# A change to a kernel

A Trainium2 kernel in raw Bass. Each change is traced through the code before it is run; then its result is given, and at the end why.

## The inputs

From the reference program:

~~~python
D_MODEL = 1024
BATCH = 1
SEQ = 256
DEPTH = 2
N_BRANCH = 4
BRANCH_W = 256
GM_GROUPS = 4
GM_CHUNK = 128
GM_GD = BRANCH_W // GM_GROUPS
POOL_WINDOWS = (2, 4, 8, 16)
POOL_GD = BRANCH_W // len(POOL_WINDOWS)
ATT_HEADS = 4
ATT_HD = BRANCH_W // ATT_HEADS
IDX_HEADS = 4
IDX_HD = 32
TOPK_MAX = 256
Q_BLOCK = 128
REL_BUCKETS = 32
REL_MAX_DIST = 128
CONV_K = 31
D_FF = 2816
EPS = 1e-6
IN_SIZES = (2 * BRANCH_W, BRANCH_W, BRANCH_W, BRANCH_W, BRANCH_W, IDX_HEADS * IDX_HD, IDX_HD, IDX_HEADS, 2 * BRANCH_W, N_BRANCH * D_MODEL)
IN_COLS = 2 * BRANCH_W + 4 * BRANCH_W + IDX_HEADS * IDX_HD + IDX_HD + IDX_HEADS + 2 * BRANCH_W + N_BRANCH * D_MODEL
HEAD_DIM = 64
ROPE_DIM = HEAD_DIM // 4
ROPE_THETA = 500000.0
NEG_INF = -1e30
RMS_EPS = 1e-6
NSA_HEADS = 4
NSA_CMP_LEN = 32
NSA_CMP_STRIDE = 16
NSA_CMP_HIDDEN = 128
NSA_SEL_LEN = 64
NSA_SEL_TOPK = 16
NSA_WINDOW = 512
NSA_FORCE_SCORE = 1e4
DIL_PATTERNS = ((128, 1), (512, 4), (2048, 16))
DIL_HEADS_PER_GROUP = 2
def setup_inputs(seed=0):
    out = dict(first_inputs(seed))
    for name, value in second_inputs(seed + 1).items():
        if name != "x":
            out[name + "_2"] = value
    return out
def setup_inputs(seed=0):
    import zlib
    import numpy as np
    out = dict(_drawn_inputs(seed))
    spreads = {}
    factors = {'gm_v_g': 3.156,
     'conv_b': 2.726,
     'conv_ln_b': 4.887,
     'ada_b_2': 5.201,
     'norm_g_2': 6.042,
     'nsa_cmp_pe_2': 8.0,
     'nsa_cmp_w1_2': 2.702,
     'fox_f_bias_2': 3.029}
    for name, (base, spread) in spreads.items():
        noise = np.random.default_rng([zlib.crc32(name.encode()), seed]).standard_normal(out[name].shape)
        drawn = base * np.exp(spread * noise) if base else spread * noise
        out[name] = jnp.asarray(drawn.astype(out[name].dtype))
    for name, factor in factors.items():
        out[name] = (out[name] * factor).astype(out[name].dtype)
    return out
~~~

## The kernel

This version passes the check below. Parts that the changes do not touch are left out, as marked.

~~~python
from contextlib import ExitStack
from dataclasses import dataclass
import numpy as np
import concourse.bass as bass
from concourse import mybir
F32 = mybir.dt.float32
F32R = mybir.dt.float32r
ALU = mybir.AluOpType
ACT = mybir.ActivationFunctionType
AX = mybir.AxisListType
P = 128
D = 1024
C = D // P
T = 256
FF = 2816
NG = FF // T
DEPTH = 2
HR, LR = 4, 5
# ... lines 19 to 23 left out
CAUSAL = P + T
SPAN = ((0, P), (P, T))
V_GATE, V_U, CONV_A, CONV_G, U_GATE, POOL_U, IDX_U, Q_U, K_U, GATES1, BR1, OUT1 = 0, 1, 2, 3, 4, 5, 6, 7, 8, 9, 25, 29
COLS1 = [(256, 256), (1280, 256), (1700, 256), (1956, 256), (0, 256), (512, 256), (1536, 160), (768, 256), (1024, 256)]
COLS1 += [(2212 + 256 * i, 256) for i in range(16)]
VU_N, WI_COLS = T + 4, 1696
# ... lines 30 to 37 left out
GROUPS2 = ["d0", "d1", "d2", "s0", "w0", "s1", "w1", "f0", "f1", "f2"]
ROPED = [DQK_U, DQK_U + 1, DQK_U + 2, KV_U, NQ_U]
SIDE2 = {4: ["lf"], 5: ["rope4", "lfb"], 6: ["rope5"], 7: ["rope6"],
         8: ["rope7", "qk d0"], 9: ["dup", "rope8", "qk d1"], 10: ["qk d2", "ke"], 12: ["fox"], 13: ["tr d0", "hid"],
         14: ["pv d0", "tr d1", "hidt"], 15: ["w2", "pv d1", "tr d2", "cqk"], 16: ["pv d2", "ctr", "qk s0"], 17: ["qk w0"],
         18: ["tr s0", "qk s1"], 19: ["cpv 0", "pv s0", "tr w0", "qk w1"], 20: ["pv w0", "tr s1", "qk f0"],
# ... lines 44 to 54 stand in the diff
    block: int
    l: int
    kind: str
    @property
    def base(self):
        return UNITS * self.index
    @property
    def key(self):
        return f"{self.block}{self.l}{self.kind}"
    @property
    def before(self):
        return STAGES[self.index - 1].key if self.index else "setup"
STAGES = [Stage(3 * (DEPTH * (b - 1) + l) + k, b, l, kind) for b in (1, 2) for l in range(DEPTH) for k, kind in enumerate(("f1", "m", "f2"))]
ADA_BODIES = {"10f1": range(3, 10), "10f2": range(2, 10), "11f1": range(2, 9), "11f2": range(2, 9), "20f1": range(2, 9)}
def ada_first(key):
    total = 0
    for k, bodies in ADA_BODIES.items():
        if k == key:
            break
        total += len(bodies)
    return total
# ... lines 76 to 102 left out
    def done(self, who, what):
        names = self.order.setdefault(who, {})
        assert (self.stage, what) not in names, (self.stage, what)
        names[self.stage, what] = len(names) + 1
        self.newest[who] = what, self.stage
        return 1
    def at(self, who, what, stage=None):
        return 1 if self.known is None else self.known[who][stage or self.stage, what]
# ... lines 111 to 116 left out
def program(nc, known, i, out):
    m = Counts(known)
    at, done = m.at, m.done
    with ExitStack() as ctx:
# ... lines 121 to 124 left out
        with nc.sbuf_tensor("raw", [P, LR, SLOT], F32) as raw:
# ... lines 126 to 147 left out
        ident = place("shared", P)
        tri = place("shared", T)
        causal = place("shared", CAUSAL)
# ... lines 151 to 168 left out
        CA = P1[:, 0:2, 0:T]
        SG = P1[:, 2:4, 0:T]
# ... lines 171 to 179 left out
        CH = place("block1", 2, 30 + T)
# ... lines 181 to 183 left out
        QKI = WS.rearrange("p g t -> p (g t)").rearrange("p (a t) -> p a t", a=2)
        WST = place("block1", 4, P)
        PW = place("block1", 2, 64)
        RC = place("block1", 2, T)
# ... lines 188 to 192 left out
        QT, KT, VT, VG = (T8[:, 2 * k:2 * k + 2, :] for k in range(4))
# ... lines 194 to 197 left out
        HN = G[:, 8:16, :].rearrange("p (u a) t -> p u (a t)", u=2)
# ... lines 199 to 208 left out
        NQ = place("block2", 2, T)
# ... lines 210 to 213 left out
        DQK = place("block2", 6, T)
# ... lines 215 to 248 left out
        ps = ctx.enter_context(nc.psum_tensor("ps", [P, 8, 512], F32))
        g_dram = nc.dram_tensor("bias_by_distance", [4, 512], F32, kind="Internal").ap()
        rows_dram = nc.dram_tensor("gain_rows", [DEPTH, 72, P], F32, kind="Internal").ap()
        raw_ready = [sem(f"raw_ready{k}") for k in range(LR)]
        hi_ready = sem("hi_ready")
        lo_ready = sem("lo_ready")
        unit_used = sem("unit_used")
# ... lines 256 to 258 left out
        const_in = sem("const_in")
# ... lines 260 to 270 left out
        pe_done, act_done, dve_done, pool_done = sem("pe_done"), sem("act_done"), sem("dve_done"), sem("pool_done")
# ... lines 272 to 287 left out
        def _(sp):
# ... lines 289 to 308 left out
            def out_part(w, j):
                view = w.rearrange("(c p) n -> p c n", p=P)
                return [(lambda s, h=h: raw[:, s, 1024 * h:1024 * h + 1024].rearrange("p (c n) -> p c n", n=512),
                         view[:, 4 * (j // 2) + 2 * h:4 * (j // 2) + 2 * h + 2, 512 * (j % 2):512 * (j % 2) + 512]) for h in range(2)]
# ... lines 313 to 323 left out
            def first_unit():
                w = i["ffn1_w_gu"][0].rearrange("(c p) (k f) -> p c k f", p=P, k=2)
                dst = raw[:, 0, 0:2048].rearrange("p (c k n) -> p c k n", c=4, k=2)
# ... lines 327 to 388 left out
            for t in range(2):
                for h in range(2):
                    part = slice(512 * h, 512 * h + 512)
# ... lines 392 to 395 left out
        def _(pool):
# ... lines 397 to 400 left out
            def inverse_root(what, dst, src):
                pool.wait_ge(dve_done, at("dve", what.replace("r", "v", 1)))
                nc.gpsimd.tensor_tensor(dst, src, neg_half[:, 0:src.shape[1]], ALU.pow).then_inc(pool_done, done("pool", what))
# ... lines 404 to 410 left out
            def load_post(s):
                if s.block == 1:
                    src = i[{"f1": "ffn1_post_g", "m": "mix_post_g", "f2": "ffn2_post_g"}[s.kind]][s.l]
                else:
                    src = gain_row(s.l, 3 + ("f1", "m", "f2").index(s.kind))
                pool.dma_start(row_post, src.partition_broadcast(P)).then_inc(post_in, 16)
            def load_pre(k):
                if k == len(STAGES):
                    src = i["final_norm_g_2"]
                else:
                    s = STAGES[k]
                    if s.block == 1:
                        src = i[{"f1": "ffn1_pre_g", "m": "mix_pre_g", "f2": "ffn2_pre_g"}[s.kind]][s.l]
                    else:
                        src = gain_row(s.l, ("f1", "m", "f2").index(s.kind))
                pool.dma_start(row_pre, src.partition_broadcast(P)).then_inc(pre_in, 16)
            def load_shift(k):
                if k < len(STAGES) and STAGES[k].block == 2:
                    s = STAGES[k]
                    pool.dma_start(row_shift, gain_row(s.l, 6 + ("f1", "m", "f2").index(s.kind)).partition_broadcast(P)).then_inc(shift_in, 16)
            def load_vrow(block, l):
                def rows(dst, src):
                    pool.dma_start(dst, src).then_inc(vrow_in, 16)
# ... lines 434 to 441 left out
            def load_ada(a):
                l, k = a // 18, a % 18
                w = i["ada_w_2"][l].rearrange("(c p) n -> p c n", p=P)
                for h in range(2):
                    if a:
                        g = next((key, g) for key in ADA_BODIES for g in ADA_BODIES[key] if ada_at(key, g) == a - 1)
                        pool.wait_ge(dve_done, at("dve", f"ada {a - 1} {4 * h + 3}", g[0]))
                    pool.dma_start(ADW[:, 4 * h:4 * h + 4, :], w[:, 4 * h:4 * h + 4, 512 * k:512 * k + 512]).then_inc(ada_in[h], 16)
# ... lines 450 to 456 left out
            def ffn(s):
                norm_tile(s.before, 1)
                m.stage = s.key
                if s.index == 0:
                    pool.wait_ge(bias_out, 16)
# ... lines 462 to 473 stand in the diff
                        else:
                            pool.wait_ge(pe_done, at("pe", "vec0", "setup"))
# ... lines 476 to 482 left out
                        nc.gpsimd.memset(CH[:, :, 0:30], 0.0).then_inc(pool_done, done("pool", "pads"))
# ... lines 484 to 491 left out
                else:
# ... lines 493 to 497 left out
                    else:
                        if s.block == 1:
                            pool.wait_ge(act_done, at("act", "vec", "11f1"))
                            for dst, src in ((DM.rearrange("p a b -> p (a b)"), i["dilated"]), (ROPE.rearrange("p a b -> p (a b)"), i["rope"]),
                                             (SWAP, i["swap"]), (DUP.rearrange("p a b -> p (a b)"), i["dup"]),
                                             (CMK.rearrange("p a b -> p (a b)"), i["cmp_add"]), (CMB.rearrange("p a b -> p (a b)"), i["cmp_keep"])):
                                small(dst, src)
# ... lines 505 to 511 stand in the diff
                    if a is not None and a + 1 < 18 * DEPTH:
                        if g + 1 in ADA_BODIES[s.key]:
                            load_ada(a + 1)
                if s.key in ADA_BODIES:
                    pool.wait_ge(dve_done, at("dve", f"ada {ada_first(s.key) + len(ADA_BODIES[s.key]) - 1} 7"))
# ... lines 517 to 524 left out
            def mix(s):
                norm_tile(s.before, 1)
                m.stage = s.key
                for u in range(OUT1):
# ... lines 529 to 539 left out
                    if s.block == 1 and u in (BR1 + 1, BR1 + 2):
                        k = u - BR1
                        for b in range(4):
                            pair = slice(2 * b, 2 * b + 2)
                            pool.wait_ge(dve_done, at("dve", f"gated {k}" if b == 3 else f"gated {k} {b}"))
# ... lines 545 to 548 left out
                    if s.block == 2 and u == BR2 + 1:
                        for b in range(4):
                            pair = slice(2 * b, 2 * b + 2)
                            pool.wait_ge(dve_done, at("dve", "gated 2" if b == 3 else f"gated 2 {b}"))
# ... lines 553 to 557 left out
                pool.wait_ge(dve_done, at("dve", "yl 3"))
                load_pre(s.index + 1)
                load_shift(s.index + 1)
                following = STAGES[s.index + 1].key
                if following in ADA_BODIES:
                    load_ada(ada_first(following))
# ... lines 564 to 569 left out
            for dst, src in ((onehot[0:32], i["onehot"]), (WI.rearrange("p a b -> p (a b)")[0:32, 0:4], i["rel_bias"]),
                             (vrow[0:8], i["c_2"].rearrange("a (c p) -> (a c) p", p=P)), (flip, i["flip"])):
                pool.dma_start(dst, src).then_inc(early_const_in, 16)
# ... lines 573 to 582 stand in the diff
                (mix if s.kind == "m" else ffn)(s)
            norm_tile(STAGES[-1].key, 1)
        def split_pieces(s, u, slot, dst):
            raw_slot = (s.base + u) % LR
            if s.kind == "m" and s.block == 1 and u == IDX_U:
                a, b = dst[:, slot, 0:2048].rearrange("p (c n) -> p c n", n=T), idx_raw.rearrange("p (c n) -> p c n", n=160)
# ... lines 589 to 591 left out
            if s.kind == "m" and s.block == 1 and u == V_U:
                n = 8 * VU_N
            if s.kind == "m" and s.block == 2 and u == VG_U:
# ... lines 595 to 599 left out
        def _(act):
            def split_hi(s, u):
                n = s.base + u
                act.wait_ge(raw_ready[n % LR], 32 * (n // LR + 1))
                if n >= HR:
                    act.wait_ge(unit_used, n - HR + 1)
                for dst, src in split_pieces(s, u, n % HR, hi):
                    last = nc.scalar.activation(dst, src, ACT.Copy)
                last.then_inc(hi_ready, 1)
            def settle():
                act.wait_ge(act_done, at("act", *m.newest["act"]))
            def unit_out(s, u):
                act.wait_ge(unit_used, s.base + u + 1)
# ... lines 613 to 617 left out
            def root(name, bank, o=0):
                act.wait_ge(pe_done, at("pe", name + " stat"))
                nc.scalar.activation(rms[:, 0, :], ps[:, bank, o:o + T], ACT.Sqrt, bias=eps).then_inc(act_done, done("act", name + " root"))
# ... lines 621 to 635 left out
            def normed(s, t):
                m.stage = s.key if s else "setup"
                scale = 32.0 if STAGES[s.index + 1 if s else 0].block == 1 else 1.0
                for a in range(2):
                    act.wait_ge(pe_done, at("pe", f"tn {t} {a}"))
                    turned = ps[:, 4 + 2 * t + a, :].rearrange("p (c k) -> p c k", c=4)
                    nc.scalar.activation(NH[:, 4 * a:4 * a + 4, tile_of(t)], turned, ACT.Copy, scale=scale).then_inc(act_done, done("act", f"nh {t} {a}"))
# ... lines 643 to 648 left out
            def hidden(g, t):
                act.wait_ge(pe_done, at("pe", f"tr {g} {t}"))
                k = 2 * (g % 2)
                nc.scalar.activation(BH[:, k:k + 2, tile_of(t)], ps[:, 2 + t, 0:T].rearrange("p (a k) -> p a k", a=2), ACT.Copy)\
                    .then_inc(act_done, done("act", f"bh {g} {t}"))
            def ffn(s):
                p = STAGES[s.index - 1] if s.index else None
                if s.index == 0:
                    split_hi(s, 1)
                    act.wait_ge(pe_done, at("pe", "vec0", "setup"))
                    nc.scalar.activation(vec0, ps[:, 2, 0:8], ACT.Copy).then_inc(act_done, done("act", "vec0"))
                    act.wait_ge(pe_done, at("pe", "bias rows", "setup"))
                    nc.scalar.activation(bias_rows[0:4], ps[0:4, 3, :], ACT.Copy).then_inc(act_done, done("act", "bias rows"))
# ... lines 662 to 672 left out
                hidden(0, 0)
# ... lines 674 to 676 left out
                if s.index == 0:
                    for h in (3, 0, 1, 2):
                        act.wait_ge(pe_done, at("pe", f"TB {h}"))
# ... lines 680 to 687 stand in the diff
                split_hi(s, 7)
                for g in range(2, NG - 1):
                    split_hi(s, unit_a(g + 1))
                    if g == VEC_BODY and vec_of(s):
                        n = vec_of(s)[2]
                        act.wait_ge(pe_done, at("pe", "vec"))
                        nc.scalar.activation(vec[:, 0:n], ps[:, 3, 0:n], ACT.Copy).then_inc(act_done, done("act", "vec"))
                    if g == ROWS_BODY and rows_of(s) is not None:
                        act.wait_ge(pe_done, at("pe", "gain rows"))
                        nc.scalar.activation(vrow[0:72, :], ps[0:72, 3, 0:P], ACT.Copy).then_inc(act_done, done("act", "gain rows"))
# ... lines 698 to 717 left out
                else:
# ... lines 719 to 722 left out
                    for h in range(2):
                        part = slice(512 * h, 512 * h + 512)
# ... lines 725 to 740 left out
            def heads_out(name, chunk):
                act.wait_ge(pe_done, at("pe", f"pv {name}"))
                nc.scalar.activation(BH[:, chunk, :], ps[:, 7, 0:T], ACT.Copy).then_inc(act_done, done("act", f"bh {chunk}"))
            def evac1(s, u):
                if u < BR1:
                    unit_out(s, u)
                bank = ps[:, u % 3, :]
# ... lines 748 to 751 left out
                elif u == POOL_U:
                    act.wait_ge(pool_done, at("pool", "pads", m.stage[:2] + "f1"))
# ... lines 754 to 758 left out
                elif u in (Q_U, K_U, IDX_U):
                    dst = {Q_U: QT, K_U: KT, IDX_U: QKI}[u]
                    ins = nc.scalar.activation(dst, bank.rearrange("p (a t) -> p a t", a=2), ACT.Copy)
                elif u == CONV_G:
                    ins = nc.scalar.activation(SG, ps[:, 4, :].rearrange("p (t c) -> p t c", t=2), ACT.Sigmoid)
                elif u < BR1:
                    k = 2 * (u - GATES1)
                    ins = nc.scalar.activation(G[:, k:k + 2, :], bank.rearrange("p (a t) -> p a t", a=2), ACT.Sigmoid)
                else:
                    return
                ins.then_inc(act_done, done("act", f"ev {u}"))
            def side1(s, work):
# ... lines 771 to 777 stand in the diff
                elif work == "pool1":
                    act.wait_ge(pe_done, at("pe", "pw"))
                    act.wait_ge(dve_done, at("dve", "bl b0"))
                    for c in range(2):
                        ins = nc.scalar.activation(BT[:, c, :], ps[:, 3, T * c:T * c + T], ACT.Copy, scale=vec[:, V1_PS + c:V1_PS + c + 1])
                    ins.then_inc(act_done, done("act", "b1"))
                    act.wait_ge(act_done, at("act", "b1"))
                    nc.scalar.activation(BH[:, 2:4, :], BT, ACT.Copy).then_inc(act_done, done("act", "bh b1"))
                elif work[:3] == "idx":
# ... lines 787 to 794 left out
                elif work == "ln1":
                    act.wait_ge(dve_done, at("dve", "xc"))
                    act.wait_ge(dve_done, at("dve", "bl b1"))
# ... lines 798 to 800 left out
                elif work == "ln3":
                    act.wait_ge(dve_done, at("dve", "lnx"))
# ... lines 803 to 807 left out
                    nc.scalar.activation(BH[:, 6:8, :], BT, ACT.Copy).then_inc(act_done, done("act", "bh b3"))
# ... lines 809 to 812 left out
            def evac2(s, u):
                if u < BR2 and u not in (W1_U, W1_U + 1):
                    unit_out(s, u)
                bank = ps[:, u % 3, :]
# ... lines 817 to 829 left out
                elif u == DVF_U:
                    for t in range(2):
                        src = ps[:, 2 + t, :]
# ... lines 833 to 904 left out
            def gated_parts(pairs):
                for b in pairs:
                    act.wait_ge(dve_done, at("dve", f"y {b}"))
                    nc.scalar.activation(NH[:, 2 * b:2 * b + 2, :], T8[:, 2 * b:2 * b + 2, :], ACT.Copy).then_inc(act_done, done("act", f"yh {b}"))
# ... lines 909 to 936 left out
            nc.scalar.activation(hi[:, 0, 0:1024], raw[:, 0, 0:1024], ACT.Copy).then_inc(act_done, done("act", "hi first"))
            act.wait_ge(raw_ready[0], 32)
            nc.scalar.activation(hi[:, 0, 1024:2048], raw[:, 0, 1024:2048], ACT.Copy).then_inc(hi_ready, 1)
# ... lines 940 to 943 left out
        def _(dve):
# ... lines 945 to 950 left out
            def split_lo(s, u):
                n = s.base + u
                dve.wait_ge(hi_ready, n + 1)
                for (dst, src), (part, _) in zip(split_pieces(s, u, n % LR, lo), split_pieces(s, u, n % HR, hi)):
                    last = nc.vector.tensor_tensor(dst, src, part.bitcast(F32), ALU.subtract)
                last.then_inc(lo_ready, 1)
# ... lines 957 to 963 stand in the diff
                else:
                    last.then_inc(dve_done, done("dve", "lo half"))
            def tile_out(s, t, h):
                if t == 1 and out_units(s)[h] is not None:
                    dve.wait_ge(unit_used, s.base + out_units(s)[h] + 1)
                else:
                    dve.wait_ge(pe_done, at("pe", f"out {t} {h}", s.key))
            def products(s, t):
# ... lines 972 to 975 left out
                for h in range(2):
# ... lines 977 to 980 left out
                    dst, row = HN[:, t, 512 * h:512 * h + 512], row_post[:, 512 * h:512 * h + 512]
# ... lines 982 to 1007 left out
            def last_tile(s):
                m.stage = s.key
                dve.wait_ge(post_in, 16 * (s.index + 1))
                for h in range(2):
                    part = slice(512 * h, 512 * h + 512)
                    tile_out(s, 1, h)
                    nc.vector.tensor_tensor(HN[:, 1, part], out_bank(1, h), row_post[:, part], ALU.mult).then_inc(dve_done, done("dve", f"hg 1 {h}"))
                    mine(f"hg 1 {h}")
                    nc.vector.tensor_tensor(X[:, 1, part], HN[:, 1, part], X[:, 1, part], ALU.add).then_inc(dve_done, done("dve", f"x 1 {h}"))
# ... lines 1017 to 1022 left out
            def norm(s, t, halves=range(2)):
# ... lines 1024 to 1030 left out
                for a in halves:
                    part = parts[a]
# ... lines 1033 to 1039 left out
            def normed_rest(s, t, halves=range(2)):
                m.stage = s.key if s else "setup"
                scale = 32.0 if STAGES[s.index + 1 if s else 0].block == 1 else 1.0
                for a in halves:
                    turned = ps[:, 4 + 2 * t + a, :].rearrange("p (c k) -> p c k", c=4)
                    dve.wait_ge(act_done, at("act", f"nh {t} {a}"))
                    dst = slice(4 * a, 4 * a + 4)
                    nc.vector.scalar_tensor_tensor(out=NL[:, dst, tile_of(t)], in0=turned, scalar=scale, in1=NH[:, dst, tile_of(t)].bitcast(F32),
                                                   op0=ALU.mult, op1=ALU.subtract).then_inc(dve_done, done("dve", f"nl {t} {a}"))
# ... lines 1049 to 1061 left out
            def hidden_rest(g, t):
                dve.wait_ge(act_done, at("act", f"bh {g} {t}"))
                k = 2 * (g % 2)
                nc.vector.tensor_tensor(BL[:, k:k + 2, tile_of(t)], ps[:, 2 + t, 0:T].rearrange("p (a k) -> p a k", a=2),
                                        BH[:, k:k + 2, tile_of(t)].bitcast(F32), ALU.subtract).then_inc(dve_done, done("dve", f"bl {g} {t}"))
# ... lines 1067 to 1097 left out
            def ffn(s):
                p = STAGES[s.index - 1] if s.index else None
                if s.index == 0:
# ... lines 1101 to 1103 left out
                    split_lo(s, 3)
# ... lines 1105 to 1109 left out
                normed_rest(p, 1)
                m.stage = s.key
                hidden_rest(0, 0)
                gate_times_up(1, 0)
# ... lines 1114 to 1121 stand in the diff
                split_lo(s, 7)
                if s.index == 0:
                    dve.wait_ge(act_done, at("act", "cond"))
                for g in range(2, NG - 1):
# ... lines 1126 to 1128 left out
                    split_lo(s, unit_a(g + 1))
# ... lines 1130 to 1142 left out
                split_lo(s, unit_d(g))
                gate_times_up(g, 0)
                hidden_rest(g, 0)
                if s.index + 1 < len(STAGES):
                    split_lo(STAGES[s.index + 1], 0)
                products(s, 0)
                new_x(s, 0)
                m.stage = s.key
                gate_times_up(g, 1)
                if s.index + 1 < len(STAGES):
# ... lines 1153 to 1165 stand in the diff
                    last_tile(s)
            def inverse_root(name, v, plus, r, root, step):
                dve.wait_ge(act_done, at("act", name + " root"))
                nc.vector.reciprocal(r, root).then_inc(dve_done, done("dve", name + " recip"))
                mine(name + " recip")
                nc.vector.scalar_tensor_tensor(out=step, in0=v, scalar=plus, in1=r, op0=ALU.add, op1=ALU.mult).then_inc(dve_done, done("dve", name + " vr"))
                mine(name + " vr")
# ... lines 1173 to 1206 left out
            def heads_rest(chunk):
                dve.wait_ge(act_done, at("act", f"bh {chunk}"))
                nc.vector.tensor_tensor(BL[:, chunk, :], ps[:, 7, 0:T], BH[:, chunk, :].bitcast(F32), ALU.subtract)\
                    .then_inc(dve_done, done("dve", f"bl {chunk}"))
            def branch_rest(k):
                dve.wait_ge(act_done, at("act", f"bh b{k}"))
                nc.vector.tensor_tensor(BL[:, 2 * k:2 * k + 2, :], BT, BH[:, 2 * k:2 * k + 2, :].bitcast(F32), ALU.subtract)\
                    .then_inc(dve_done, done("dve", f"bl b{k}"))
            def side1(s, u, work):
# ... lines 1216 to 1258 left out
                elif what == "idx":
# ... lines 1260 to 1270 left out
                                                                 in1=SCf[:, o:o + w], op0=ALU.mult, op1=ALU.add)
                        ins.then_inc(dve_done, done("dve", f"score {t} {h}"))
                    mine(f"score {t} 3")
                    nc.vector.tensor_tensor(WKf[:, o:o + w], SCf[:, o:o + w], causal[:, o:o + w], ALU.add).then_inc(dve_done, done("dve", f"scores {t}"))
                elif work == "convh":
                    dve.wait_ge(act_done, at("act", f"ev {CONV_G}"))
                    nc.vector.tensor_tensor(CA, SG, ps[:, 2, :].rearrange("p (t c) -> p t c", t=2), ALU.mult).then_inc(dve_done, done("dve", "convh"))
                elif what == "top":
                    j = int(g)
                    mine(f"taken {j - 1}" if j else "scores 1")
                    take_wait()
                    for t, (o, w) in enumerate(SPAN):
# ... lines 1283 to 1289 left out
                    if j == 7:
# ... lines 1291 to 1293 left out
                        nc.vector.tensor_tensor(SM, SM, causal, ALU.add).then_inc(dve_done, done("dve", "SM"))
                        mine("SM")
                elif what == "taps":
                    passed = sum(n for v, n in TAPS_AT.items() if v < u)
                    for tap in range(passed, passed + TAPS_AT[u]):
                        for c in range(2):
                            if tap:
                                mine(f"tap {tap - 1} {c}")
                            else:
                                dve.wait_ge(act_done, at("act", "convt"))
# ... lines 1304 to 1313 left out
                elif work == "ln2":
                    mean_square("ln", 7, T)
                    nc.vector.tensor_tensor(ACC, ACC, spread(rms[:, 1, :], 1, 2), ALU.mult).then_inc(dve_done, done("dve", "lnx"))
# ... lines 1317 to 1323 left out
            def side2(s, work):
                what, _, g = work.partition(" ")
                if work[:4] == "rope":
# ... lines 1327 to 1336 left out
                    else:
                        dst = NQ if u == NQ_U else DQK[:, 2 * (u - DQK_U):2 * (u - DQK_U) + 2, :]
# ... lines 1339 to 1443 left out
            def gated(gates, n, pairs=range(4)):
                for b in pairs:
                    dve.wait_ge(pe_done, at("pe", f"br {n} {b}"))
                    v = gates[:, 2 * b:2 * b + 2, :].rearrange("p a t -> p (a t)")
                    nc.vector.tensor_tensor(v, v, ps[:, 4 * (1 - n % 2) + b, :], ALU.mult).then_inc(dve_done, done("dve", f"gated {n}" if b == 3 else f"gated {n} {b}"))
            def merged(gates, n, sum_before, pairs):
# ... lines 1450 to 1455 left out
                for b in pairs:
                    dve.wait_ge(act_done, at("act", f"yh {b}"))
                    nc.vector.tensor_tensor(NL[:, 2 * b:2 * b + 2, :], T8[:, 2 * b:2 * b + 2, :], NH[:, 2 * b:2 * b + 2, :].bitcast(F32),
                                            ALU.subtract).then_inc(dve_done, done("dve", f"yl {b}"))
            def mix(s):
# ... lines 1461 to 1465 left out
                for u in range(OUT1):
# ... lines 1467 to 1489 left out
                    if s.block == 2 and u == BR2 + 1:
                        gated(G2[:, 8:16, :], 2)
# ... lines 1492 to 1496 left out
                split_lo(s, OUT1 + 2)
                split_lo(s, OUT1 + 3)
                split_lo(STAGES[s.index + 1], 0)
                products(s, 0)
# ... lines 1501 to 1508 stand in the diff
            norm(None, 0)
            dve.wait_ge(act_done, at("act", "hi first"))
            nc.vector.tensor_tensor(lo[:, 0, 0:1024], raw[:, 0, 0:1024], hi[:, 0, 0:1024].bitcast(F32), ALU.subtract)\
                .then_inc(dve_done, done("dve", "lo first"))
            normed_rest(None, 0, range(1))
            dve.wait_ge(hi_ready, 1)
            nc.vector.tensor_tensor(lo[:, 0, 1024:2048], raw[:, 0, 1024:2048], hi[:, 0, 1024:2048].bitcast(F32), ALU.subtract).then_inc(lo_ready, 1)
            normed_rest(None, 0, range(1, 2))
            for s in STAGES:
                (mix if s.kind == "m" else ffn)(s)
        @block_.tensor
        def _(pe):
            def take_wait():
                nc.tensor.matmul(ps[:, 3, 0:1], zero[:, 0:P], zero[:, 0:1], start=True, stop=True)
            def ready(s, u):
                pe.wait_ge(lo_ready, s.base + u + 1)
# ... lines 1525 to 1537 left out
            def tokens(dst, u, n, a, w, t, chunks=range(C)):
                for c in chunks:
                    wh, wl = weights(u, n * c + a, n * c + a + w)
                    last = three(dst, NH[:, c, tile_of(t)], NL[:, c, tile_of(t)], wh, wl, c == 0, c == C - 1, True, skip=True)
                return last
# ... lines 1543 to 1559 left out
            def turn_hidden(g, t):
                pe.wait_ge(dve_done, at("dve", f"hf {g} {t}"))
                if g:
                    pe.wait_ge(dve_done, at("dve", f"bl {g - 1} {t}"))
# ... lines 1564 to 1714 left out
            def unit1(stage, u):
                s = u
                ready(stage, u)
                bank = ps[:, u % 3, :]
# ... lines 1719 to 1723 left out
                else:
                    if u == BR1:
                        pe.wait_ge(dve_done, at("dve", "bl 5"))
# ... lines 1727 to 1729 left out
                    if k < 2:
                        branch_unit(s, k, [(0, 2 * k), (1024, 2 * k + 1)], True, True).then_inc(unit_used, 1)
                    elif k == 3:
# ... lines 1733 to 1735 left out
                        branch_unit(ahead, 2, [(0, 4), (1024, 5)], True, True, range(2, 4)).then_inc(unit_used, 1)
                        branch_unit(s, 3, [(0, 6), (1024, 7)], True, True, range(2, 4)).then_inc(unit_used, 1)
                    return
                last.then_inc(unit_used, 1)
            def branch_unit(s, n, chunks, first, final, pairs=range(4)):
                base = 4 * (1 - n % 2)
                for k in range(2 * pairs[0], 2 * pairs[-1] + 2):
                    if k % 2 == 0 and first and n >= 2:
                        pe.wait_ge(dve_done, at("dve", f"gated {n - 2}" if k == 6 else f"gated {n - 2} {k // 2}"))
# ... lines 1745 to 1755 left out
            def side1(s, work):
                what, _, g = work.partition(" ")
                if work == "gm0":
                    pe.wait_ge(act_done, at("act", f"ev {V_U}"))
                    for k in range(4):
                        last = nc.tensor.transpose(ps[:, 3, P * k:P * k + P], WS[:, k, :], ident)
                    last.then_inc(pe_done, done("pe", "wsT"))
                elif work == "gm1":
                    pe.wait_ge(dve_done, at("dve", "VN"))
                    for k in range(4):
                        for t in range(2):
                            o = T * (k // 2) + P * t
# ... lines 1768 to 1774 stand in the diff
                            last = nc.tensor.transpose(ps[:, 5, T * c + P * t:T * c + P * t + P], CA[:, t, P * c:P * c + P], ident)
                    last.then_inc(pe_done, done("pe", "convt"))
                elif work == "pool1":
                    pe.wait_ge(dve_done, at("dve", "pd"))
                    take_wait()
                    for k in range(4):
                        rows = slice(64 * (k % 2), 64 * (k % 2) + 64)
# ... lines 1782 to 1784 left out
                elif what == "idx":
# ... lines 1786 to 1798 left out
                elif work == "ln2":
# ... lines 1800 to 1802 left out
                    last.then_inc(pe_done, done("pe", "ln stat"))
# ... lines 1804 to 1807 left out
                    k = int(g)
                    turned(P1, k, k, (act_done, at("act", f"pt {k - 1}")) if k else None)
# ... lines 1810 to 1816 stand in the diff
                bank = ps[:, u % 3, :]
                if u < BR2:
# ... lines 1819 to 1830 left out
                elif u == BR2:
                    pe.wait_ge(dve_done, at("dve", "nm 9"))
                    pe.wait_ge(act_done, at("act", "pt 9"))
                    pe.wait_ge(dve_done, at("dve", "bl 4"))
                    branch_unit(s, 0, [(0, 0), (1024, 1)], True, True, range(0, 3))
                    pe.wait_ge(dve_done, at("dve", "bl 5"))
# ... lines 1837 to 1843 left out
                last.then_inc(unit_used, 1)
            def side2(s, work):
# ... lines 1846 to 1871 left out
                elif work == "hidt":
                    pe.wait_ge(act_done, at("act", "hid"))
                    take_wait()
                    nc.tensor.transpose(ps[:, 3, 448:480], HT[0:32, :], ident[0:32, 0:32]).then_inc(pe_done, done("pe", "hidt"))
# ... lines 1876 to 1897 left out
                elif what == "cpv":
                    j = int(g)
                    pe.wait_ge(act_done, at("act", "ptc"))
                    pe.wait_ge(dve_done, at("dve", "bl 2" if j == 0 else "bl 0"))
# ... lines 1902 to 1921 left out
            def out_part(u, t, chunks=range(4)):
                j = u - OUT1
                for c in chunks:
                    k = 4 * (j // 2) + c
                    wh, wl = weights(u, 512 * c, 512 * c + 512)
                    last = three(out_bank(t, j % 2), NH[:, k, tile_of(t)], NL[:, k, tile_of(t)], wh, wl, k == 0, k == C - 1, True, skip=True)
                return last
            def mix(s):
                p = s.before
                def tokens_of(u, t, chunks=range(C)):
                    if s.block == 1 and u == V_U:
                        return tokens(ps[:, (1, 3)[t], 0:VU_N], u, VU_N, 0, VU_N, t, chunks)
                    if s.block == 2 and u == DVF_U:
                        return tokens(ps[:, 2 + t, 0:262], u, 262, 0, 262, t, chunks)
                    n = 140 if s.block == 2 and u == VG_U else T
                    return tokens(ps[:, 4 if u == 3 else u, n * t:n * t + n], u, n, 0, n, t, chunks)
                ready(s, 0)
                pe.wait_ge(dve_done, at("dve", "nl 0 0", p))
                tokens_of(0, 0, range(0, 4))
                pe.wait_ge(dve_done, at("dve", "nl 0 1", p))
                tokens_of(0, 0, range(4, 8))
# ... lines 1943 to 1953 left out
                tokens_of(0, 1, range(4, 8)).then_inc(unit_used, 1)
                tokens_of(1, 1).then_inc(unit_used, 1)
                tokens_of(2, 1).then_inc(unit_used, 1)
                tokens_of(3, 1).then_inc(unit_used, 1)
                pe.wait_ge(small_in, small_target(s.block, s.l))
                for u in range(2, OUT1):
                    if u > 3:
                        (unit1 if s.block == 1 else unit2)(s, u)
                    for work in side_work(s, u):
# ... lines 1963 to 1984 stand in the diff
                out_part(o + 3, 1, range(2, 4)).then_inc(unit_used, 1)
            m.stage = "setup"
# ... lines 1987 to 1990 left out
            nc.tensor.transpose(ps[:, 2, 0:8], vrow[0:8, :], ident[0:8, 0:8]).then_inc(pe_done, done("pe", "vec0"))
# ... lines 1992 to 2007 left out
    c["causal"] = causal_tiles(lambda t, s: s <= t)
# ... lines 2009 to 2022 left out
    for base in (0, 64):
# ... lines 2024 to 2031 left out
    both = np.concatenate([half, half], 1)
# ... lines 2033 to 2057 left out
~~~

## The check

Each version is built for the chip and then run in the instruction-level simulator with its race detector on. The run must end, and the outputs must be finite and agree with the reference within bounds. A version can fail by a data race, a semaphore race, a deadlock, NaN or inf, wrong values, a read of memory that it has not written, or a refusal by the build. The simulator fills memory that was never written with NaN and refuses most reads of bytes that still belong to an earlier tile.

## Change 1, to the kernel above

~~~diff
--- before.py
+++ after.py
@@ -44,11 +44,11 @@
          21: ["cpv 1", "pv s1", "tr w1", "qk f1"], 22: ["pv w1", "tr f0", "qk f2"], 23: ["pv f0", "tr f1"],
          24: ["pv f1", "tr f2"], 25: ["pv f2"]}
 CHUNK2 = {"w0": 0, "w1": 1, "d2": 2, "f0": 3, "f1": 4, "f2": 5}
-SIDE1 = {2: ["gm0"], 4: ["convh"], 5: ["gm1", "taps"], 6: ["pool0"], 7: ["pool1", "taps"], 8: ["idx 0", "taps"], 9: ["idx 1", "taps"],
+SIDE1 = {2: ["gm0"], 4: ["convh"], 5: ["convt", "gm1"], 6: ["pool0"], 7: ["pool1", "taps"], 8: ["idx 0", "taps"], 9: ["idx 1", "taps"],
          **{10 + j: [f"top {j}", "taps"] for j in range(8)},
          18: ["qk 0", "taps"], 19: ["ln1"], 20: ["tr 0", "qk 1"], 21: ["ln2"], 22: ["pv 0", "tr 1"], 23: ["pv 1", "ln3"]}
 TAPS = 31
-TAPS_AT = {5: 3, 7: 3, 8: 3, 9: 2, 10: 2, 11: 2, 12: 3, 13: 2, 14: 2, 15: 3, 16: 2, 17: 2, 18: 2}
+TAPS_AT = {7: 3, 8: 3, 9: 3, 10: 3, 11: 2, 12: 3, 13: 3, 14: 2, 15: 3, 16: 2, 17: 2, 18: 2}
 @dataclass(frozen=True)
 class Stage:
     index: int
@@ -462,12 +462,19 @@
                     for t in range(2):
                         pool.dma_start(brev.rearrange("p (h t) w -> p h t w", t=2)[:, :, t, :],
                                        bass.AP(g_dram.tensor, P * (1 - t), [[1, P], [512, 4], [1, T]])).then_inc(bias_in, 16)
+                    pool.wait_ge(raw_ready[4], 32)
+                    for dst, src in ((tri, i["tri"]), (causal, i["causal"]), (RC.rearrange("p a b -> p (a b)"), i["rcount"])):
+                        pool.dma_start(dst, src).then_inc(const_in, 16)
+                    load_post(s)
                 if s.index:
                     pool.wait_ge(dve_done, at("dve", "hg 1 1", s.before))
                     load_post(s)
                 pool.wait_ge(dve_done, at("dve", "n 1 1", s.before))
                 if s.kind == "f1":
                     load_pre(s.index + 1)
+                    pool.wait_ge(hi_ready, s.base + 6)
+                    if s.index and s.key in ADA_BODIES:
+                        load_ada(ada_first(s.key))
                     if s.block == 1:
                         if s.l:
                             pool.wait_ge(act_done, at("act", "vec", "10f1"))
@@ -505,7 +512,6 @@
                         load_vrow(2, 0 if s.block == 1 else s.l + 1)
                 if s.index == 0:
                     pool.wait_ge(pe_done, at("pe", "TB 2"))
-                if s.kind == "f1" and s.key in ADA_BODIES:
                     load_ada(ada_first(s.key))
                 for g in range(2, NG - 1):
                     a = ada_at(s.key, g)
@@ -573,10 +579,6 @@
             pool.wait_ge(pool_done, at("pool", "neg_half"))
             norm_tile("setup", 0)
             m.stage = "setup"
-            pool.wait_ge(raw_ready[1], 32)
-            for dst, src in ((tri, i["tri"]), (causal, i["causal"]), (RC.rearrange("p a b -> p (a b)"), i["rcount"])):
-                pool.dma_start(dst, src).then_inc(const_in, 16)
-            load_post(STAGES[0])
             pool.wait_ge(act_done, at("act", "bias rows", "setup"))
             pool.dma_start(g_dram, bias_rows[0:4]).then_inc(bias_out, 16)
             for s in STAGES:
@@ -680,8 +682,8 @@
                         nc.scalar.activation(TB[:, h, :], ps[:, 4 + h, 0:CAUSAL], ACT.Copy, scale=8.0).then_inc(act_done, done("act", f"TB {h}"))
                     nc.scalar.activation(cond, vec0, ACT.Silu).then_inc(act_done, done("act", "cond"))
                 hidden(1, 0)
+                hidden(0, 1)
                 split_hi(s, 5)
-                hidden(0, 1)
                 silu(s, 1, 1)
                 split_hi(s, 6)
                 hidden(1, 1)
@@ -771,7 +773,7 @@
                 if work == "gm1":
                     act.wait_ge(dve_done, at("dve", "b0"))
                     nc.scalar.activation(BH[:, 0:2, :], BT, ACT.Copy).then_inc(act_done, done("act", "bh b0"))
-                elif work == "convh":
+                elif work == "convt":
                     act.wait_ge(pe_done, at("pe", "convt"))
                     act.wait_ge(pool_done, at("pool", "pads", m.stage[:2] + "f1"))
                     nc.scalar.activation(CH[:, :, 30:30 + T], ps[:, 5, :].rearrange("p (c t) -> p c t", c=2), ACT.Copy).then_inc(act_done, done("act", "convt"))
@@ -957,7 +959,7 @@
             def split_lo_half(s, u, k):
                 n = s.base + u
                 dve.wait_ge(hi_ready, n + 1)
-                part = slice(1024 * k, 1024 * k + 1024)
+                part = slice(1024, 8 * VU_N if (s.kind, s.block, u) == ("m", 1, V_U) else 2048) if k else slice(0, 1024)
                 last = nc.vector.tensor_tensor(lo[:, n % LR, part], raw[:, n % LR, part], hi[:, n % HR, part].bitcast(F32), ALU.subtract)
                 if k:
                     last.then_inc(lo_ready, 1)
@@ -1114,8 +1116,8 @@
                 split_lo(s, 4)
                 hidden_rest(1, 0)
                 gate_times_up(0, 1)
+                hidden_rest(0, 1)
                 split_lo(s, 5)
-                hidden_rest(0, 1)
                 gate_times_up(1, 1)
                 split_lo(s, 6)
                 hidden_rest(1, 1)
@@ -1153,13 +1155,9 @@
                     mean_square_new(s, 0)
                     hidden_rest(g, 1)
                     norm(s, 0)
-                    if s.block == 1:
-                        split_lo(STAGES[s.index + 1], 1)
-                        normed_rest(s, 0)
-                    else:
-                        split_lo_half(STAGES[s.index + 1], 1, 0)
-                        normed_rest(s, 0)
-                        split_lo_half(STAGES[s.index + 1], 1, 1)
+                    split_lo_half(STAGES[s.index + 1], 1, 0)
+                    normed_rest(s, 0)
+                    split_lo_half(STAGES[s.index + 1], 1, 1)
                 else:
                     hidden_rest(g, 1)
                     mean_square_new(s, 0)
@@ -1501,8 +1499,9 @@
                 new_x(s, 0)
                 mean_square_new(s, 0)
                 norm(s, 0)
-                split_lo(STAGES[s.index + 1], 1)
+                split_lo_half(STAGES[s.index + 1], 1, 0)
                 normed_rest(s, 0)
+                split_lo_half(STAGES[s.index + 1], 1, 1)
             m.stage = "setup"
             nc.vector.memset(zero[:, :], 0.0).then_inc(dve_done, done("dve", "zero"))
             mean_square_new(None, 0)
@@ -1768,7 +1767,7 @@
                             last = nc.tensor.matmul(ps[64 * (k % 2):64 * (k % 2) + 64, 3, o:o + P], VG[:, t, 64 * k:64 * k + 64], WST[:, k, :],
                                                     start=True, stop=True)
                     last.then_inc(pe_done, done("pe", "mixed"))
-                elif work == "convh":
+                elif work == "convt":
                     pe.wait_ge(dve_done, at("dve", "convh"))
                     for c in range(2):
                         for t in range(2):
@@ -1810,7 +1809,7 @@
                 elif what == "pv":
                     k = int(g)
                     values(k, lambda t, e: VT[:, t, 64 * (2 * k + e):64 * (2 * k + e) + 64], True, True,
-                           (dve_done, at("dve", "bl 4" if k else "lnx")))
+                           (dve_done, at("dve", "bl 4" if k else "ln vr")))
             def unit2(stage, u):
                 s = u
                 ready(stage, u)
@@ -1963,22 +1962,23 @@
                         (side1 if s.block == 1 else side2)(s, work)
                 o = OUT1
                 ready(s, o)
+                pe.wait_ge(dve_done, at("dve", "yl 0"))
+                out_part(o, 0, range(0, 2))
                 pe.wait_ge(dve_done, at("dve", "yl 1"))
-                out_part(o, 0)
+                out_part(o, 0, range(2, 4))
                 ready(s, o + 1)
                 out_part(o + 1, 0)
                 if s.block == 1:
                     pe.wait_ge(dve_done, at("dve", "gated 2 2"))
                 out_part(o, 1).then_inc(unit_used, 1)
-                if s.block == 1:
-                    pe.wait_ge(dve_done, at("dve", "gated 2"))
-                    out_part(o + 1, 1, range(0, 2))
                 ready(s, o + 2)
+                pe.wait_ge(dve_done, at("dve", "yl 2"))
+                out_part(o + 2, 0, range(0, 2))
                 pe.wait_ge(dve_done, at("dve", "yl 3"))
-                out_part(o + 2, 0).then_inc(pe_done, done("pe", "out 0 0"))
+                out_part(o + 2, 0, range(2, 4)).then_inc(pe_done, done("pe", "out 0 0"))
                 ready(s, o + 3)
                 out_part(o + 3, 0).then_inc(pe_done, done("pe", "out 0 1"))
-                out_part(o + 1, 1, range(2 if s.block == 1 else 0, 4)).then_inc(unit_used, 1)
+                out_part(o + 1, 1).then_inc(unit_used, 1)
                 out_part(o + 2, 1).then_inc(unit_used, 1)
                 out_part(o + 3, 1, range(0, 2))
                 turn_normed(s.key, 0)
~~~

### Trace

1. Hunks in order.
 - SIDE1/TAPS_AT: `convh` stays at u=4, a new `convt` is put at u=5, and the taps leave u=5.
 - Pool ffn: tri, causal, RC and the first row_post load move behind `raw_ready[4]`. A `hi_ready` wait is added for f1, and load_ada moves.
 - Setup: the old loads go.
 - ACT and DVE ffn: `hidden(0,1)`/`hidden_rest(0,1)` move ahead of unit 5's split.
 - ACT and PE side1: the conv transpose is renamed `convt` (bank 5, CH).
 - split_lo_half: its upper bound becomes 2080 for V_U. It is now used in every ffn and mix ending that has a next stage.
 - `pv 0` waits on `ln vr` in place of `lnx`.
 - PE mix ending: out_part is divided by chunks, with new waits `yl 0` and `yl 2`. The wait `gated 2` goes.

2. Taps. The new table gives 3+3+3+3 = 12 (u=7..10), then +2=14, +3=17, +3=20, +2=22, +3=25, +2=27, +2=29, +2=31. That equals `TAPS = 31`. Each key 7..18 has a `taps` item in SIDE1. At u=7 `passed` is 0, so tap 0 takes `dve.wait_ge(act_done, at("act", "convt"))`. At u=12 passed is 14, and tap 14 waits on tap 13 by `mine`. At u=18 passed is 29 and taps 29 and 30 close the run. No tap is lost or doubled.

3. Conv chain. DVE at u=4 waits `ev 3` and writes CA. PE at u=5 waits `convh` and transposes CA to bank 5. ACT waits `convt` and the pads, then writes CH. PE does `convt` before `gm1`, so the ACT order (convt, then gm1 on `b0`) has no cycle. For bank 5's later writer, ACT's `ev 6` follows its bank 5 read on a strict FIFO queue. The waits inside idx are left out.

4. Is bank 2 safe? Unit 2 (CONV_A) lies in bank 2, and DVE `convh` reads `ps[:, 2, :]`. Unit 5 also has `u % 3` = 2. Formerly PE's u=4 side item waited on `convh` before unit 5; now that wait comes after unit1(5). Two places could order it. One is `ready(stage, 5)`, through DVE's split position. The other is the bank wait in the omitted lines at the head of unit1. No printed evac1 branch properly serves CONV_A, since the gates branch would give k = 2*(2-9). So how bank 2's reuse is handled lies in lines left out. The printed text shows neither a missing wait nor its presence. This is the open risk.

5. Pool, stage 0. The wait `raw_ready[4] >= 32` is met by unit 4's two DMAs of 16, and slot 4 is in its first use. tri, causal and RC still raise const_in. The first `load_post` is issued once, as `if s.index:` covers the other stages. post_in therefore keeps one step of 16 per stage.

6. Pool, `hi_ready >= s.base + 6`. Unit 5's split raises hi_ready to base+6, and all increments come from ACT in order. Could ACT need a later pool action first? ACT before split 5 needs TB, whose bias loads come earlier in pool order. `vec`, gain rows and ada work belong to bodies g>=2, after split 7. Nothing printed forms a cycle.

7. load_ada. In stage 0 it stays after `TB 2`. For 11f1 the first index is 7+8=15, and load_ada waits for `ada 14 3` and `ada 14 7` in 10f2. For 20f1 it is 29, which waits on ada 28 in 11f2. ADW is therefore free when refilled. The f2 first loads still sit at mix's end, so none is issued twice.

8. hidden(0,1). DVE has `gate_times_up(0, 1)` before hidden_rest(0,1), which supplies `hf 0 1` to PE's turn. ACT then waits `tr 0 1` before splitting 5. This hangs only if PE asks ready(5) before turn_hidden(0,1). PE's ffn order is left out. Both consumers moved together, and neither needs unit 5's data.

9. split_lo_half. For 10f1 to 10m, V_U holds 8*260 = 2080 elements. Halves 0:1024 and 1024:2080 cover the same columns that split_pieces gives. Block 2's f1 to m ending already used 2048. The ffn unit 1 also used it in block 2's f2 to f1 ending. `lo half` is recorded once per stage, so the assert in `done` holds. In mix the second half follows normed_rest, which needs ACT `nh 0 a` and PE `tn 0 a`. PE issues turn_normed(s.key, 0) without asking for the next stage's unit 1, so there is no cycle. lo_ready still rises in unit order.

10. `pv 0` on `ln vr`. The statistics are at bank 7, offset T. ACT's root reads them before `recip`, and the `vr` step takes `in0=v`. lnx itself reads ACC and rms only. The Newton steps between are partly left out; they can work from `step` and `r`. The name follows from `name + " vr"` with name "ln". Waiting for that DVE completion covers both printed kinds of read.

11. Output parts. Unit o chunks 0,1 are k=0,1, written by `yl 0`; chunks 2,3 need `yl 1`. Unit o+2 gives k=4,5 for `yl 2` and k=6,7 for `yl 3`. yl b waits `yh b`, so NH is ready as well. start stays on k==0 and stop on k==7, once per tile and half.

12. Is the first bank free at `yl 0`? y 0 sums every branch's pair 0, so gated 2 pair 0 has been read before yl 0 on the DVE. The removed `gated 2` guarded the second half of tile 1. That part now comes after `yl 3`, which follows the gated product of pair 3. `gated 2 2` stays for out_part(o,1). unit_used increments keep the order o, o+1, o+2, o+3. Splitting unit o+3 into hi needs only units through o-1 used, so holding four units at once does not block.

13. Weighing: the counts, names, chunk waits and half-split bounds close. The riskiest access is unit 5's write to bank 2 against DVE's convh read. No printed line closes it; since that bank's reuse must be handled specially in unit1's omitted head, the printed code gives no definite fault. Second is the PE turn order of step 8, which would be a deadlock. The forecast is a pass, with a data race on bank 2 as the leading alternative.

Verdict before the run: it passes the check (chance of passing: 72 in 100).

### Result

The version failed with a data race.

~~~text
PsumBankConflict: PSUM bank conflict (core 0): DVE READ(ps) and the earlier PE WRITE(ps) both use PSUM bank 2, partitions 0-31, and nothing orders them: the earlier instruction is PE instruction #1159 and engine DVE is only synchronized with PE instructions through #1103.
Prior Instruction I-10135 :  PE Matmult out=[dt.float32@ps_set+1024:[[4096, 128], [1, 256]]] in=[dt.float32r@NL_set+512:[[2048, 128], [1, 256]], dt.float32r@hi_set+4704:[[8384, 128], [1, 128]]] start_tensor_calc=False stop_tensor_calc=False tile_size=(128, 128) tile_position=(0, 0) 
Current Instruction I-5100 : DVE TensorTensor wait:S[act_done]>=72 out=[dt.float32@arena_set+11323:[[21700, 128], [384, 2], [1, 256]]] in=[dt.float32@arena_set+12091:[[21700, 128], [384, 2], [1, 256]], dt.float32@ps_set+1024:[[4096, 128], [1, 512]]] op=AluOpType.mult  update:S[dve_done]++1
~~~

## Trying a fix

Step 4 named this: DVE `convh` reads bank 2 (`ps_set+1024`, `act_done>=72`) while PE #1159 is a 256-wide feature-major write of likely unit 5. Moving PE's `convh` wait behind `unit1(5)` exposed it. That wait must precede the unit's first matmul; `convt` can stay.

~~~diff
--- before.py
+++ after.py
@@ -1715,4 +1715,6 @@
                 s = u
                 ready(stage, u)
+                if u == POOL_U:
+                    pe.wait_ge(dve_done, at("dve", "convh"))
                 bank = ps[:, u % 3, :]
                 if u < BR1 and u != CONV_A + 3:
~~~

The wait puts every unit 5 write to bank 2 after the DVE read. Before the change PE made the same wait at the end of u=4, so `convh` did not need unit 5 then and a new cycle is unlikely. No count changes. The remaining risk is a second fault hidden behind this one, in bank 5's reuse, the omitted DVE lines or the new `yl` waits, since the run stopped in the first mix stage. Chance of passing: 85 in 100.

The patched version passed the check.

The pass confirms that the bank 2 pair is ordered; the patched version was not run on a chip. It cures the fault and adds no more order than the read needs. It gives up the overlap of `convh` with unit 5's matmuls. The wait left in `convt` is now redundant, and no printed line shows another place to mend. "Unit 5" rested on left-out lines, and "the run stopped in the first mix stage" is likely, not shown.

## Why change 1 failed

Program order on two engines orders nothing between them. A bank may be rewritten only once the writer's queue has waited for its reader, or for something that is itself ordered after that read. The old `convh` item on PE at u=4 gave unit 5 that order as a side effect. On a chip the fault is harmful: unit 5 may overwrite CONV_A, and the Trainium skill's PSUM page says that overlapping engines in one bank and quadrant raise an error and can return wrong data (not run).

The trace in hindsight. Step 4 reached the exact pair. It then supposed that some other wait might protect the bank, and step 13 turned that into "gives no definite fault". The printed code leaned the other way: the diff adds no replacement wait, and `convh` has its own completion name. A removed ordering edge that nothing in the diff replaces deserved to decide the forecast. `ready` could have replaced it only if DVE made unit 5's split after `convh`, because `lo_ready` is raised in DVE's order. Step 4 was right to name that possibility. The position is in lines left out, and the message shows that the order was not there. The context of the patch later printed one line of `unit1`'s head, `if u < BR1 and u != CONV_A + 3:`. `CONV_A + 3` is 5, so the head does treat unit 5 apart, but by leaving it out of that condition, whose body is not printed. Special handling there was no sign of a wait for unit 5, as step 13 took it to be.

Step 3 leaves a gap as well. ACT's `ev 6` reads bank 0, but its completion can still order ACT's earlier bank 5 read before a later writer of bank 5, provided that this writer waits for `ev 6`. The step itself says that the waits inside idx are left out, so it does not show bank 5's reuse closed. The patched version still uses bank 5 and passed, so the check found no fault there. The tap sums, the 2080 elements and the ada indices recount correctly.

To carry over. When a side item on the PE queue is moved past a unit, list the waits that it carried and compute which bank the overtaken unit writes; if another engine still has to read that bank, the moved wait may have been its only protection.
